# A change to a kernel

A Trainium2 kernel in raw Bass. Each change is traced through the code before it is run; then its result is given, and at the end why.

## The inputs

From the reference program:

~~~python
D_MODEL = 1024
BATCH = 1
SEQ = 256
DEPTH = 2
N_HEADS = 8
N_KV_HEADS = 2
HEAD_DIM = 64
GQA_GROUP = N_HEADS // N_KV_HEADS
WINDOW = 128
ATTN_BLOCK = WINDOW
Q_DIM = N_HEADS * HEAD_DIM
KV_DIM = N_KV_HEADS * HEAD_DIM
N_BUCKETS = 32
MAX_DISTANCE = 128
POOL_WINDOWS = (2, 4, 8, 16)
POOL_GROUPS = 4
POOL_GROUP_DIM = 128
POOL_DIM = POOL_GROUPS * POOL_GROUP_DIM
GMLP_CHUNK = 128
GMLP_GROUPS = 4
GMLP_DIM = 512
GMLP_GROUP_DIM = GMLP_DIM // GMLP_GROUPS
N_BRANCHES = 3
GATE_DIM = N_BRANCHES * D_MODEL
SPLIT_POINTS = (Q_DIM, Q_DIM + KV_DIM, Q_DIM + 2 * KV_DIM, Q_DIM + 2 * KV_DIM + POOL_DIM, Q_DIM + 2 * KV_DIM + POOL_DIM + GMLP_DIM, Q_DIM + 2 * KV_DIM + POOL_DIM + 2 * GMLP_DIM)
IN_DIM = Q_DIM + 2 * KV_DIM + POOL_DIM + 2 * GMLP_DIM + GATE_DIM
PEER_HEADS = 8
N_KEYS = 128
N_EXPERTS = N_KEYS * N_KEYS
PEER_TOPK = 16
PEER_QDIM = 256
PEER_HALF = PEER_QDIM // 2
PEER_BLOCK = 128
EPS = 1e-6
NEG_INF = -1e30
kernel_name = "hybrid_gated_swa_pool_gmlp_peer"
def setup_inputs(seed: int = 0) -> dict:
    key = jax.random.key(seed)
    ks = jax.random.split(key, 24)
    f32 = jnp.float32
    L, D = DEPTH, D_MODEL
    def nrm(k, shape, scale):
        return jax.random.normal(k, shape, f32) * scale
    return {
        "x": nrm(ks[0], (BATCH, SEQ, D), 1.0),
        "rel_bias": nrm(ks[1], (N_BUCKETS, N_HEADS), 0.5),
        "final_gain": 1.0 + nrm(ks[2], (D,), 0.02),
        "attn_norm_gain": 1.0 + nrm(ks[3], (L, D), 0.02),
        "w_in": nrm(ks[4], (L, D, IN_DIM), D ** -0.5),
        "b_gate": nrm(ks[5], (L, GATE_DIM), 0.02),
        "attn_sinks": nrm(ks[6], (L, N_HEADS), 0.5),
        "w_pool": nrm(ks[7], (L, POOL_GROUPS, POOL_GROUP_DIM, POOL_GROUP_DIM), POOL_GROUP_DIM ** -0.5),
        "pool_scale": 1.0 + nrm(ks[8], (L, POOL_DIM), 0.02),
        "gmlp_v_gain": 1.0 + nrm(ks[9], (L, GMLP_DIM), 0.02),
        "w_spatial": nrm(ks[10], (L, GMLP_GROUPS, GMLP_CHUNK, GMLP_CHUNK), GMLP_CHUNK ** -0.5),
        "b_spatial": 1.0 + nrm(ks[11], (L, GMLP_GROUPS, GMLP_CHUNK), 0.02),
        "w_branch_a": nrm(ks[12], (L, Q_DIM, D), Q_DIM ** -0.5),
        "w_branch_b": nrm(ks[13], (L, POOL_DIM, D), POOL_DIM ** -0.5),
        "w_branch_c": nrm(ks[14], (L, GMLP_DIM, D), GMLP_DIM ** -0.5),
        "w_out": nrm(ks[15], (L, D, D), D ** -0.5),
        "ffn_norm_gain": 1.0 + nrm(ks[16], (L, D), 0.02),
        "peer_w_query": nrm(ks[17], (L, D, PEER_HEADS * PEER_QDIM), D ** -0.5),
        "peer_sub_keys1": nrm(ks[18], (L, N_KEYS, PEER_HALF), PEER_HALF ** -0.5),
        "peer_sub_keys2": nrm(ks[19], (L, N_KEYS, PEER_HALF), PEER_HALF ** -0.5),
        "peer_expert_u": nrm(ks[20], (L, N_EXPERTS, D), D ** -0.5),
        "peer_expert_v": nrm(ks[21], (L, N_EXPERTS, D), PEER_HEADS ** -0.5),
    }
def setup_inputs(seed=0):
    import zlib
    import numpy as np
    out = dict(_drawn_inputs(seed))
    spreads = {}
    factors = {'final_gain': 2.777,
     'b_gate': 2.976,
     'attn_sinks': 4.851,
     'gmlp_v_gain': 3.179,
     'b_spatial': 2.674}
    for name, (base, spread) in spreads.items():
        noise = np.random.default_rng([zlib.crc32(name.encode()), seed]).standard_normal(out[name].shape)
        drawn = base * np.exp(spread * noise) if base else spread * noise
        out[name] = __import__('jax').numpy.asarray(drawn.astype(out[name].dtype))
    for name, factor in factors.items():
        out[name] = (out[name] * factor).astype(out[name].dtype)
    return out
~~~

## The kernel

This version passes the check below. Parts that the changes do not touch are left out, as marked.

~~~python
from contextlib import ExitStack
import numpy as np
import concourse.bass as bass
from concourse import mybir
F32 = mybir.dt.float32
F32R = mybir.dt.float32r
U32 = mybir.dt.uint32
ALU = mybir.AluOpType
ACT = mybir.ActivationFunctionType
AX = mybir.AxisListType
P = 128
D = 1024
KD = D // P
S = 256
TT = S // P
DEPTH = 2
HEADS, HD = 8, 64
QC = HEADS * HD // P
WINDOW = 128
BUCKETS, MAX_DIST = 32, 128
GROUPS = 4
POOL_WINDOWS = (2, 4, 8, 16)
PAD = 16
BR = 3
PH, TOPK, NK = 8, 16, 128
HALF_N = 512
EPS = 1e-6
NEG = -1e30
LOW = -3e38
TILE = 1024
RING = 4
STEPS = 4
BODY = 32
T_PARAM = 0
T_Q = T_PARAM + 2
T_K = T_Q + QC
T_V = T_K + 1
T_PZ = T_V + 1
T_GU = T_PZ + GROUPS
T_GV = T_GU + GROUPS
T_MIX = T_GV + 4
MIX_HALF = BR * 6
T_WO = T_MIX + 2 * MIX_HALF
T_WQ = T_WO + 8
T_PU = T_WQ + 2 * PH
PARKED = 40
HELD = 16
EARLY = PARKED + HELD
T_HU = T_PU + PARKED
T_PV = T_HU + HELD
T_HV = T_PV + PARKED
T_MU = T_HV + HELD
NT = T_PU + 2 * NK
assert T_PU % RING == 0 and PARKED % RING == 0 and NK % RING == 0 and RING == 4
MAIN = NK - EARLY
PER = BODY // KD
HIS = NT - 2 - HELD
LOP = T_PV + MAIN
TERMS = ((0, 0), (0, 1), (1, 0))
C_SK = 0
C_WPOOL = C_SK + 2 * NK
C_WSP = C_WPOOL + GROUPS * P
C_AGAIN = C_WSP + GROUPS * P
C_FGAIN = C_AGAIN + KD
C_BGATE = C_FGAIN + KD
C_PSCALE = C_BGATE + BR * KD
C_VGAIN = C_PSCALE + GROUPS
C_SINK = C_VGAIN + GROUPS
C_BSP = C_SINK + HEADS
C_END = C_BSP + GROUPS * P
assert C_END <= 2 * TILE
K_ID = 0
K_IOTA = K_ID + P
K_CINV = K_IOTA + P
K_TRIL = K_CINV + GROUPS * S
K_OH = K_TRIL + P
NDIST = 2 * P + P - 1
K_END = K_OH + NDIST
PLAN = (
# ... lines 80 to 85 left out
NG = len(PLAN)
NBANK = 8
NGV = sum(who == "V" for _, who in PLAN)
NGA = NG - NGV
NCHAIN = 59
NSCAL = 14
def taken_before(group):
    return (sum(who == "V" for _, who in PLAN[:group]), sum(who == "A" for _, who in PLAN[:group]))
def bank_of(group):
    late = first("h2T")
    return group % NBANK if group < late else 4 + (group - late) % 4
def last_in_bank(group):
    if group >= first("h2T"):
        return group - 4 if group - 4 >= first("h2T") else None
    return group - NBANK if group >= NBANK else None
def first(name):
    return [n for n, _ in PLAN].index(name)
def program(nc, x_in, stream, consts_in, rel_in, fgain_in, out):
    ctx = ExitStack()
    with ctx:
        def sb(name, shape, dt=F32):
            return ctx.enter_context(nc.sbuf_tensor(name, shape, dt))
        def sem(name):
            return ctx.enter_context(nc.semaphore(name))
# ... lines 110 to 118 left out
        coef = sb("coef", [P, 2, 2, S], F32R)
        assert nc.sbuf_base == coef_base + 4 * 2 * 2 * S
        ids = sb("ids", [P, 2 * P])
        stat = sb("stat", [P, 16])
        used = [0]
        def part(*shape, dt=F32, at=None):
            n = int(np.prod(shape))
            a = used[0] if at is None else at
            if at is None:
                used[0] += n
            v = area[:, a:a + n]
            if dt != F32:
                v = v.bitcast(dt)
            if len(shape) == 1:
                return v
            names = [f"a{i}" for i in range(len(shape))]
            return v.rearrange(f"p ({' '.join(names)}) -> p {' '.join(names)}", **dict(zip(names[1:], shape[1:])))
        def halves_part(name, *shape):
            a = used[0]
            used[0] = a + 2 * int(np.prod(shape))
            return nc.alloc_sbuf_tensor_at(name, [P, 2, *shape], F32R, offset=area_base + 4 * a)
        gates_t = area[:, :].rearrange("p (e t) -> p e t", t=S)
# ... lines 141 to 172 left out
        used[0] = 2 * TILE
        qqT = part(PH, 2, S)
        used[0] = max(used[0], PARKED * S)
# ... lines 176 to 187 left out
        sel = part(3, TT, P)
        used[0] = max(used[0], used_mix)
        assert used[0] <= S * NK, used[0]
        x_row = x[:, :, :].rearrange("p t d -> p (t d)")
        selT = x_row[:, 0:3 * S].rearrange("p (c t) -> p c t", c=3)
        onehot1 = x_row[:, 3 * S:7 * S].rearrange("p (s u k) -> p s u k", s=STEPS, u=2)
        onehot2 = nc.alloc_sbuf_tensor_at("onehot2", [P, STEPS, 2, NK], F32, offset=coef_base)
        bank = [ctx.enter_context(nc.psum_tensor(f"bank{i}", [P, HALF_N], F32)) for i in range(NBANK)]
        acc = bank[0:4]
        bank_g = bank[4:6]
        bank_u = bank[6:8]
# ... lines 199 to 202 left out
        scratch = nc.dram_tensor("rel_scratch", (HEADS, P, NDIST), F32).ap()
        held = nc.dram_tensor("held_blocks", (HELD, P, S), F32).ap()
        ident = ids[:, K_ID:K_ID + P]
# ... lines 206 to 208 left out
        loaded = [sem(f"loaded{i}") for i in range(RING)]
        tiles_used = sem("tiles_used")
# ... lines 211 to 221 left out
        lo_pool = sem("lo_pool")
        lo_vector = sem("lo_vector")
# ... lines 224 to 231 left out
        groups_done = sem("groups_done")
        taken_v = sem("taken_v")
        taken_a = sem("taken_a")
# ... lines 235 to 245 left out
        sel_ready = sem("sel_ready")
# ... lines 247 to 249 left out
        outer_done = sem("outer_done")
        table_ready = sem("table_ready")
        act_done = sem("act_done")
        parked_ready = sem("parked_ready")
        hi_pool = sem("hi_pool")
        held_stored = [sem(f"held_stored{i}") for i in range(2)]
        held_loaded = [sem(f"held_loaded{i}") for i in range(2)]
        product_ready = sem("product_ready")
        coef_hi = sem("coef_hi")
        coef_ready = sem("coef_ready")
# ... lines 260 to 263 left out
        NQ = S // 2
        NG4 = S // 4
        block = ctx.enter_context(nc.Block())
        @block.sync
        def _(sp):
# ... lines 269 to 271 left out
            sp.dma_start(relx[0:BUCKETS, :], rel_in).then_inc(rel_loaded, 16)
            def load(n, s, l):
                sp.dma_start(ring[:, s, :], stream[bass.ds(l * NT + n, 1)].rearrange("a p c -> (a p) c"))\
                    .then_inc(loaded[s], 16)
            for k in range(2):
                sp.sem_inc(held_stored[k], 16)
            with sp.Fori(0, DEPTH) as l:
                sp.wait_ge(lo_pool, l * LOP + 1)
                sp.wait_ge(lo_vector, l * NK + 1)
                for s in range(RING):
                    load(s, s, l)
                sp.wait_ge(params_ready, l + 1)
                sp.dma_start(maps, consts_in[:, K_CINV:K_OH]).then_inc(maps_loaded, 16)
                sp.wait_ge(rel_written, 16)
                sp.dma_start(bias, bass.AP(scratch.tensor, P - 1, [[NDIST - 1, P], [P * NDIST, HEADS], [1, 2 * P]]))\
                    .then_inc(bias_loaded, 16)
                with sp.Fori(1, T_HU // RING + 1) as r:
                    for s in range(RING):
                        sp.wait_ge(lo_pool, l * LOP + r * RING + (s - RING + 2))
                        load(r * RING + s, s, l)
                with sp.Fori(0, HELD // RING) as r:
                    for s in range(RING):
                        sp.wait_ge(act_done, l * NK + r * RING + (PARKED + s + 1))
                        sp.dma_start(held[bass.ds(r * RING + s, 1)].rearrange("a p t -> (a p) t"), act[:, s % 2, :])\
                            .then_inc(held_stored[s % 2], 16)
                        sp.wait_ge(lo_pool, l * LOP + r * RING + (T_HU + s + 2))
                        load(r * RING + (T_HU + RING + s), s, l)
                for k in range(2):
                    sp.wait_ge(held_stored[k], l * (16 * HELD // 2) + 16 * (HELD // 2 + 1))
                def reload(h, k):
                    sp.dma_start(act[:, k, :], held[bass.ds(h, 1)].rearrange("a p t -> (a p) t")).then_inc(held_loaded[k], 16)
                for k in range(2):
                    reload(k, k)
                with sp.Fori(0, PARKED // RING) as r:
                    for s in range(RING):
                        sp.wait_ge(lo_vector, l * NK + r * RING + (s + 2))
                        load(r * RING + (T_PV + RING + s), s, l)
                def load_held(r, s, more):
                    sp.wait_ge(lo_vector, l * NK + r * RING + (PARKED + s + 2))
                    load(r * RING + (T_HV + RING + s), s, l)
                    if more:
                        sp.wait_ge(coef_ready, l * NK + r * RING + (PARKED + s + 1))
                        reload(r * RING + (s + 2), s % 2)
                with sp.Fori(0, HELD // RING - 1) as r:
                    for s in range(RING):
                        load_held(r, s, True)
                for s in range(RING):
                    load_held(HELD // RING - 1, s, s < 2)
                for s in range(RING):
                    if s in (0, 1, 3):
                        sp.wait_ge(lo_pool, l * LOP + (T_PV + 1 + (1, 2, 0, 3)[s]))
                    else:
                        sp.wait_ge(lo_vector, l * NK + (EARLY + 2))
                    load(T_MU + RING + s, s, l)
                with sp.Fori(2, 2 * MAIN // RING) as r:
                    for s in range(RING):
                        if s % 2:
                            sp.wait_ge(lo_pool, l * LOP + r * 2 + (T_PV + 1 + (s - 1) // 2))
                        else:
                            sp.wait_ge(lo_vector, l * NK + r * 2 + (EARLY - 1 + s // 2))
                        load(r * RING + (T_MU + s), s, l)
            sp.wait_ge(x_ready, 4 * DEPTH + 4)
# ... lines 334 to 339 left out
        def _(pool):
            pool.memset(relx[BUCKETS:BUCKETS + 1, :], NEG).then_inc(rel_low, 1)
            pool.wait_ge(rel_low, 1)
            pool.wait_ge(rel_vector, 1)
            pool.dma_start(scratch, relv.unsqueeze(1).to_broadcast([HEADS, P, NDIST])).then_inc(rel_written, 16)
            pool.wait_ge(consts_loaded, 16)
            pool.sem_inc(lo_pool, 1)
            def subtract(s):
                pool.tensor_tensor(halves[:, s, 1, :], ring[:, s, :], halves[:, s, 0, :].bitcast(F32), ALU.subtract)\
                    .then_inc(lo_pool, 1)
            def low(n, s, l, before=0):
                pool.wait_ge(hi_done, l * HIS + n - (before + 1))
                subtract(s)
            with pool.Fori(0, DEPTH) as l:
                pool.wait_ge(params_ready, l + 1)
                pool.sem_inc(lo_pool, 2)
                low(2, 2, l)
                low(3, 3, l)
                pool.wait_ge(maps_loaded, l * 16 + 16)
                for g in range(GROUPS):
                    i = pool.tensor_tensor(wsp[:, g, :], par[:, C_WSP + g * P:C_WSP + (g + 1) * P], tril, ALU.mult)
                i.then_inc(wsp_ready, 1)
                with pool.Fori(1, T_HU // RING) as r:
                    for s in range(RING):
                        low(r * RING + s, s, l)
                with pool.Fori(0, HELD // RING) as r:
                    for s in range(RING):
                        n = r * RING + (T_HU + s)
                        pool.wait_ge(tiles_used, l * NT + n - (RING - 1))
                        pool.wait_ge(loaded[s], l * (16 * NT // RING) + (n - s) * (16 // RING) + 16)
                        pool.tensor_tensor(halves[:, s, 0, :], ring[:, s, :], stat[:, 12:13].to_broadcast([P, TILE]),
                                           ALU.mult).then_inc(hi_pool, 1)
                        pool.wait_ge(hi_pool, l * HELD + r * RING + (s + 1))
                        subtract(s)
                low(T_MU, 0, l, HELD)
                with pool.Fori(0, (MAIN - 1) // 2) as r:
                    low(r * 4 + (T_MU + 1), 1, l, HELD)
                    low(r * 4 + (T_MU + 3), 3, l, HELD)
                low(NT - 3, 1, l, HELD)
        @block.scalar
        def _(a):
# ... lines 381 to 383 left out
                def squares(i):
                    wait(i)
                    hf, t = divmod(i, TT)
                    h = slice(hf * HALF_N, (hf + 1) * HALF_N)
                    a.activation(hn[:, t, h], x[:, t, h], ACT.Square, accum_out=stat[:, 6 * hf + t:6 * hf + t + 1])\
                        .then_inc(scal, 1)
# ... lines 390 to 401 left out
            with a.Fori(0, DEPTH) as l:
                g = [0]
                next_tile = [2]
                def high(n, s):
                    a.wait_ge(loaded[s], l * (16 * NT // RING) + (n - s) * (16 // RING) + 16)
                    a.activation(halves[:, s, 0, :], ring[:, s, :], ACT.Copy).then_inc(hi_done, 1)
                def high_up_to(last):
                    while next_tile[0] <= last:
                        n = next_tile[0]
                        if n >= RING:
                            a.wait_ge(tiles_used, l * NT + (n - RING + 1))
                        high(n, n % RING)
                        next_tile[0] += 1
                def group(name):
                    while PLAN[g[0]][1] != "A":
                        g[0] += 1
                    assert PLAN[g[0]][0] == name, (PLAN[g[0]], name)
                    a.wait_ge(groups_done, l * NG + (g[0] + 1))
                    g[0] += 1
                    return bank[bank_of(g[0] - 1)]
                def high_rows(name):
                    for c in range(4):
                        n, t = divmod(c, TT)
                        a.wait_ge(taken_v, l * NGV + taken_before(first(name) + c + 1)[0])
                        a.activation(hT[:, 0, 4 * n:4 * n + 4, t * P:(t + 1) * P], turned[:, c], ACT.Copy)\
                            .then_inc(hi_rows, 1)
# ... lines 428 to 495 left out
                for h in range(PH):
                    high_up_to(T_WQ + 2 * h + 1 + 3)
                    b = group("qq")
                    a.activation(qqT[:, h], b[:, :].rearrange("p (c t) -> p c t", c=2), ACT.Copy).then_inc(taken_a, 1)
                for n in range(8):
                    b = group("score")
                    a.activation(row[:, n // 4, 2 * (n % 4):2 * (n % 4) + 2].rearrange("p h c k -> p (h c k)"),
                                 b[:, :], ACT.Copy).then_inc(taken_a, 1)
                def gelu(o, s):
                    a.activation(o, bank_u[s][:, 0:S], ACT.Gelu_apprx_tanh).then_inc(act_done, 1)
                high_up_to(T_PU + RING - 1)
                a.activation(stat[:, 13:14], one, ACT.Gelu_apprx_tanh)
                def park(b, s):
                    gelu(gates_t[:, bass.ds(b, 1), :].rearrange("p e t -> p (e t)"), s % 2)
                with a.Fori(0, PARKED // RING - 1) as r:
                    for s in range(RING):
                        a.wait_ge(tiles_used, l * NT + r * RING + (T_PU + s + 1))
                        high(r * RING + (T_PU + RING + s), s)
                        park(r * RING + s, s)
                for s in range(RING):
                    a.wait_ge(tiles_used, l * NT + (T_HU - RING + s + 1))
                    park(PARKED - RING + s, s)
                a.wait_ge(shifted_ready, l + 1)
                a.activation(sel[:, 2], sel[:, 2], ACT.Exp).then_inc(gexp_ready, 1)
                for t in range(TT):
                    b = group("sel")
                    a.activation(selT[:, :, t * P:(t + 1) * P], b[:, 0:3 * P].rearrange("p (c t) -> p c t", c=3),
                                 ACT.Copy).then_inc(taken_a, 1)
                a.wait_ge(taken_a, l * NGA + NGA)
                a.activation(stat[:, 13:14], one, ACT.Gelu_apprx_tanh)
                with a.Fori(0, NQ // BODY) as j:
                    def square(q):
                        if q >= STEPS:
                            a.wait_ge(outer_done, l * NQ + j * BODY + (q - STEPS + 1))
                        a.activation(onehot1[:, q % STEPS, 1, :], iota, ACT.Square,
                                     bias=selT[:, 0, bass.ds(j * (2 * BODY) + (2 * q + 1), 1)], scale=-1.0)\
                            .then_inc(square_done, 1)
                    def onehot(q):
                        a.wait_ge(square_done, l * NQ + j * BODY + (q + 1))
                        rows = onehot1[:, q % STEPS, 1, :]
                        a.activation(rows, rows, ACT.Relu, bias=one, scale=-4.0).then_inc(onehot_ready, 1)
                    def table(g4):
                        a.wait_ge(outer_done, l * NQ + j * BODY + 2 * (g4 + 1))
                        a.activation(gates_t[:, PARKED:, bass.ds(j * (2 * BODY) + 4 * g4, 4)],
                                     bank_g[g4 % 2][:, :].rearrange("p (t e) -> p e t", t=4)[:, PARKED:, :], ACT.Copy)\
                            .then_inc(table_ready, 1)
                    def hold(i):
                        a.wait_ge(tiles_used, l * NT + j * PER + (T_HU + i + 1))
                        a.wait_ge(held_stored[i % 2], l * (16 * HELD // 2) + j * (16 * PER // 2) + 16 * (i // 2 + 1))
                        gelu(act[:, i % 2, :], i % 2)
# ... lines 546 to 560 left out
                with a.Fori(0, EARLY // RING) as r:
                    for s in range(RING):
                        a.wait_ge(tiles_used, l * NT + r * RING + (T_PV + s + 1))
                        high(r * RING + (T_PV + RING + s), s)
                def main(p, s, block=None, last=False):
                    a.wait_ge(tiles_used, l * NT + p + (T_MU + 1))
                    if not last:
                        high(p + (T_MU + RING), s)
                    if block is not None:
                        k = 1 if s == 1 else 0
                        a.wait_ge(coef_ready, l * NK + block - 1)
                        gelu(act[:, k, :], k)
                main(0, 0, EARLY)
# ... lines 574 to 585 left out
        def _(v):
# ... lines 587 to 593 left out
            with v.Fori(0, DEPTH) as l:
                links = [1]
                def link(ins):
                    links[0] += 1
                    ins.then_inc(chain, 1)
                    v.wait_ge(chain, l * NCHAIN + links[0])
                g = [0]
                def group(name):
                    while PLAN[g[0]][1] != "V":
                        g[0] += 1
                    assert PLAN[g[0]][0] == name, (PLAN[g[0]], name)
                    v.wait_ge(groups_done, l * NG + (g[0] + 1))
                    g[0] += 1
                    return bank[bank_of(g[0] - 1)]
                def halve(halves, full):
                    link(v.tensor_copy(halves[0], full))
                    return v.tensor_tensor(halves[1], full, halves[0].bitcast(F32), ALU.subtract)
# ... lines 611 to 623 left out
                def rstd(n, at, to):
                    v.wait_ge(root_ready, l * 3 + n)
                    v.reciprocal(stat[:, to:to + 2], stat[:, at:at + 2]).then_inc(rstd_ready, 1)
                    v.wait_ge(rstd_ready, l * 3 + n)
                def diagonals():
                    for t in range(TT):
                        i = v.tensor_scalar(diag[:, t, :], ident, stat[:, 4 + t:5 + t], None, ALU.mult)
                    i.then_inc(diag_ready, 1)
# ... lines 632 to 726 left out
                def then_search(ins):
                    links[0] += 1
                    ins.then_inc(chain, 1)
                    v.wait_ge(chain, l * NCHAIN + links[0])
                    v.memset(stat[:, 14:15], 0.0)
# ... lines 732 to 786 left out
                for t in range(TT):
                    i = v.tensor_tensor(gate[:, t], gate[:, t], gs[:, t].unsqueeze(2).to_broadcast([P, PH, TOPK]), ALU.mult)
                i.then_inc(sel_ready, 1)
                with v.Fori(0, NQ // BODY) as j:
                    v.wait_ge(taken_a, l * NGA + NGA)
                    v.wait_ge(act_done, l * NK + PARKED)
                    def onehots(q):
                        s = q % STEPS
                        if q >= STEPS:
                            v.wait_ge(outer_done, l * NQ + j * BODY + (q - STEPS + 1))
                        for u in range(2):
                            key1, key2, weight = (selT[:, c, bass.ds(j * (2 * BODY) + (2 * q + u), 1)] for c in range(3))
                            if u == 0:
                                v.tensor_scalar(onehot1[:, s, 0, :], iota, key1, None, ALU.is_equal)
                            i = v.tensor_scalar(onehot2[:, s, u, :], iota, key2, weight, ALU.is_equal, ALU.mult)
                        i.then_inc(onehots_ready, 1)
                    def gate_parked(g4):
                        v.wait_ge(table_ready, l * NG4 + j * (BODY // 2) + (g4 + 1))
                        place = gates_t[:, 0:PARKED, bass.ds(j * (2 * BODY) + 4 * g4, 4)]
                        v.tensor_tensor(place, bank_g[g4 % 2][:, :].rearrange("p (t e) -> p e t", t=4)[:, 0:PARKED, :],
                                        place, ALU.mult).then_inc(parked_ready, 1)
                    for q in range(BODY):
                        onehots(q)
                        if q % 2 == 0 and q >= 4:
                            gate_parked(q // 2 - 2)
                    gate_parked(BODY // 2 - 2)
                    gate_parked(BODY // 2 - 1)
                def low(b, n, s):
                    v.wait_ge(hi_done, l * HIS + n - (HELD + 1))
                    v.tensor_tensor(halves[:, s, 1, :], ring[:, s, :], halves[:, s, 0, :].bitcast(F32), ALU.subtract)\
                        .then_inc(lo_vector, 1)
                def parked(b, k, s, reuse):
                    low(b, b + T_PV, s)
                    if reuse:
                        v.wait_ge(tiles_used, l * NT + b + (T_PV - 1))
                    full = gates_t[:, bass.ds(b, 1), :].rearrange("p e t -> p (e t)")
                    v.tensor_copy(coef[:, k, 0, :], full).then_inc(coef_hi, 1)
                    v.wait_ge(coef_hi, l * NK + b + 1)
                    v.tensor_tensor(coef[:, k, 1, :], full, coef[:, k, 0, :].bitcast(F32), ALU.subtract)\
                        .then_inc(coef_ready, 1)
                v.wait_ge(parked_ready, l * NG4 + NG4)
                for b in range(RING):
                    parked(b, b % 2, b % RING, b >= 2)
                with v.Fori(1, PARKED // RING) as r:
                    for s in range(RING):
                        parked(r * RING + s, s % 2, s, True)
                def gated(b, k, n, s, used_at, held=False):
                    low(b, n, s)
                    if held:
                        v.wait_ge(held_loaded[k], l * (16 * HELD // 2) + (b - (PARKED + k)) * (16 // 2) + 16)
                    else:
                        v.wait_ge(act_done, l * NK + b + 1)
                    full = act[:, k, :]
                    v.tensor_tensor(full, full, gates_t[:, bass.ds(b, 1), :].rearrange("p e t -> p (e t)"),
                                    ALU.mult).then_inc(product_ready, 1)
                    v.wait_ge(product_ready, l * (NK - PARKED) + b - (PARKED - 1))
                    v.wait_ge(tiles_used, l * NT + used_at)
                    v.tensor_copy(coef[:, k, 0, :], full).then_inc(coef_hi, 1)
                    v.wait_ge(coef_hi, l * NK + b + 1)
                    v.tensor_tensor(coef[:, k, 1, :], full, coef[:, k, 0, :].bitcast(F32), ALU.subtract)\
                        .then_inc(coef_ready, 1)
                with v.Fori(0, HELD // RING) as r:
                    for s in range(RING):
                        b = r * RING + (PARKED + s)
# ... lines 851 to 857 left out
                gated(NK - 1, 1, NT - 1, 3, NT - 3)
                v.wait_ge(tiles_used, l * NT + NT)
                for hf in range(2):
                    for t in range(TT):
# ... lines 862 to 864 left out
            v.wait_ge(root_ready, 3 * DEPTH + 1)
            v.reciprocal(stat[:, 4:6], stat[:, 2:4]).then_inc(rstd_ready, 1)
            v.wait_ge(fgain_loaded, 16)
            v.wait_ge(rstd_ready, 3 * DEPTH + 1)
# ... lines 869 to 872 left out
        def _(pe):
            pe.wait_ge(consts_loaded, 16)
            pe.wait_ge(rel_loaded, 32)
            pe.wait_ge(rel_low, 1)
            pe.matmul(bank[0][0:HEADS, 0:NDIST], relx, oh, start=True, stop=True).then_inc(rel_product, 1)
            pe.wait_ge(rel_vector, 1)
            with pe.Fori(0, DEPTH) as l:
                g = [0]
                def group(name):
                    assert PLAN[g[0]][0] == name, (PLAN[g[0]], name)
                    prev = last_in_bank(g[0])
                    if prev is not None:
                        tv, ta = taken_before(prev + 1)
                        if PLAN[prev][1] == "V":
                            pe.wait_ge(taken_v, l * NGV + tv)
                        else:
                            pe.wait_ge(taken_a, l * NGA + ta)
                    g[0] += 1
                    return bank[bank_of(g[0] - 1)]
                def tile(n, k):
                    pe.wait_ge(lo_pool, l * LOP + n + 2)
                    return halves[:, n % RING].rearrange("p h (k c) -> p h k c", k=k)
                def product(o, stationary, moving, begin=True, end=True):
                    for n, (a, b) in enumerate(TERMS):
                        i = pe.matmul(o, stationary[a], moving[b], start=begin and n == 0, stop=end and n == len(TERMS) - 1)
                        first_of = i if n == 0 else first_of
                    return first_of, i
                def columns(n, o, second=None):
                    w = tile(n, KD)
                    for k in range(KD):
                        if second is not None and k == KD // 2:
                            pe.wait_ge(scaled, second)
                        one, i = product(o, (w[:, 0, k], w[:, 1, k]), (hT[:, 0, k], hT[:, 1, k]), k == 0, k == KD - 1)
                        if k == 0:
                            one.then_inc(tiles_used, 1)
                    return i
                def transpose_rows(name):
                    for n in range(2):
                        for t in range(TT):
                            b = group(name)
                            for k in range(4):
                                i = pe.matmul(b[:, k * P:(k + 1) * P], x[:, t, (4 * n + k) * P:(4 * n + k + 1) * P],
                                              diag[:, t, :], start=True, stop=True)
                            i.then_inc(groups_done, 1)
# ... lines 917 to 1065 left out
                def u_product(s, k, opens=False, chunks=range(KD)):
                    w = halves[:, s].rearrange("p h (k c) -> p h k c", k=KD)
                    for c in chunks:
                        one, i = product(bank_u[k][:, 0:S], (w[:, 0, c], w[:, 1, c]), (hT[:, 0, c], hT[:, 1, c]), c == 0,
                                         c == KD - 1)
                        if opens and c == 0:
                            one.then_inc(tiles_used, 1)
                    if chunks[-1] == KD - 1:
                        i.then_inc(tiles_used, 1)
                def v_product(b, s, k):
                    pe.wait_ge(lo_vector, l * NK + b + 2)
                    pe.wait_ge(coef_ready, l * NK + b + 1)
                    for t in range(TT):
                        for a, e in TERMS:
                            for hf in range(2):
                                i = pe.matmul(acc[2 * t + hf][:, :], coef[:, k, a, t * P:(t + 1) * P],
                                              halves[:, s, e, hf * HALF_N:(hf + 1) * HALF_N], start=False, stop=True,
                                              skip_group_check=True)
                    i.then_inc(tiles_used, 1)
                pe.wait_ge(taken_a, l * NGA + NGA - 2)
                for s in range(RING):
                    pe.wait_ge(lo_pool, l * LOP + (T_PU + s + 2))
                    if s >= 2:
                        pe.wait_ge(act_done, l * NK + (s - 1))
                    u_product(s, s % 2, opens=s == 0)
                with pe.Fori(1, PARKED // RING) as r:
                    for s in range(RING):
                        pe.wait_ge(lo_pool, l * LOP + r * RING + (T_PU + s + 2))
                        pe.wait_ge(act_done, l * NK + r * RING + (s - 1))
                        u_product(s, s % 2)
                pe.wait_ge(sel_ready, l + 1)
                for t in range(TT):
                    b = group("sel")
                    for c in range(3):
                        i = pe.transpose(b[:, c * P:(c + 1) * P], sel[:, c, t, :], ident)
                    i.then_inc(groups_done, 1)
                assert g[0] == NG
                with pe.Fori(0, NQ // BODY) as j:
                    for q in range(BODY):
                        s, g4 = q % STEPS, q // 2
                        pe.wait_ge(onehots_ready, l * NQ + j * BODY + (q + 1))
                        pe.wait_ge(onehot_ready, l * NQ + j * BODY + (q + 1))
                        if q % 2 == 0 and g4 >= 2:
                            pe.wait_ge(parked_ready, l * NG4 + j * (BODY // 2) + (g4 - 1))
                        for u in range(2):
                            o = (2 * q + u) % 4 * NK
                            i = pe.matmul(bank_g[g4 % 2][:, o:o + NK], onehot1[:, s, u, :], onehot2[:, s, u, :],
                                          start=True, stop=True)
                        i.then_inc(outer_done, 1)
                        if q % 2 == 0:
                            continue
                        block_of, c = q // KD, q % KD - 1
                        if c == 0:
                            pe.wait_ge(lo_pool, l * LOP + j * PER + (T_HU + block_of + 2))
                            pe.wait_ge(act_done, l * NK + j * PER + (PARKED + block_of - 1))
                        u_product(block_of, block_of % 2, chunks=[c, c + 1])
                with pe.Fori(0, EARLY // RING) as r:
                    for s in range(RING):
                        v_product(r * RING + s, s, s % 2)
                def u_main(b, s, k):
                    pe.wait_ge(lo_pool, l * LOP + b + (T_PV - EARLY + 2))
                    pe.wait_ge(act_done, l * NK + b - 1)
                    u_product(s, k)
# ... lines 1129 to 1160 left out
    def cols(w, c0, n):
        return w[:, c0:c0 + n * P].reshape(KD, P, n, P).transpose(2, 1, 0, 3).reshape(n, P, TILE)
# ... lines 1163 to 1203 left out
def kernel(**inputs):
# ... lines 1205 to 1215 left out
    args = [nc.dram_tensor(f"in_{n}", a.shape, mybir.dt.from_np(a.dtype), kind="ExternalInput").ap()
            for n, a in arrays.items()]
    out = nc.dram_tensor("out_y", (1, S, D), F32, kind="ExternalOutput").ap()
# ... lines 1219 to 1222 left out
~~~

## The check

Each version is built for the chip and then run in the instruction-level simulator with its race detector on. The run must end, and the outputs must be finite and agree with the reference within bounds. A version can fail by a data race, a semaphore race, a deadlock, NaN or inf, wrong values, a read of memory that it has not written, or a refusal by the build. The simulator fills memory that was never written with NaN and refuses most reads of bytes that still belong to an earlier tile.

## Change 1, to the kernel above

~~~diff
--- before.py
+++ after.py
@@ -172,7 +172,6 @@
         used_mix = used[0]
         used[0] = 2 * TILE
         qqT = part(PH, 2, S)
-        used[0] = max(used[0], PARKED * S)
         row = part(TT, PH, 2, NK)
         val = part(TT, PH, 2, TOPK)
         idx = part(TT, PH, 2, TOPK, dt=U32)
@@ -201,7 +200,7 @@
         relv = act_row[0:HEADS, HEADS:HEADS + NDIST]
         oh = area[0:BUCKETS + 1, S * NK - NDIST:S * NK]
         scratch = nc.dram_tensor("rel_scratch", (HEADS, P, NDIST), F32).ap()
-        held = nc.dram_tensor("held_blocks", (HELD, P, S), F32).ap()
+        held = nc.dram_tensor("held_blocks", (EARLY, P, S), F32).ap()
         ident = ids[:, K_ID:K_ID + P]
         iota = ids[:, K_IOTA:K_IOTA + P]
         cinv = maps[:, 0:GROUPS * S].rearrange("p (g t) -> p g t", g=GROUPS)
@@ -250,7 +249,6 @@
         outer_done = sem("outer_done")
         table_ready = sem("table_ready")
         act_done = sem("act_done")
-        parked_ready = sem("parked_ready")
         hi_pool = sem("hi_pool")
         held_stored = [sem(f"held_stored{i}") for i in range(2)]
         held_loaded = [sem(f"held_loaded{i}") for i in range(2)]
@@ -282,41 +280,50 @@
                     load(s, s, l)
                 sp.wait_ge(params_ready, l + 1)
                 sp.dma_start(maps, consts_in[:, K_CINV:K_OH]).then_inc(maps_loaded, 16)
+                for s in range(RING):
+                    sp.wait_ge(lo_pool, l * LOP + (s + 2))
+                    load(RING + s, s, l)
                 sp.wait_ge(rel_written, 16)
                 sp.dma_start(bias, bass.AP(scratch.tensor, P - 1, [[NDIST - 1, P], [P * NDIST, HEADS], [1, 2 * P]]))\
                     .then_inc(bias_loaded, 16)
-                with sp.Fori(1, T_HU // RING + 1) as r:
+                with sp.Fori(2, T_PU // RING + 1) as r:
                     for s in range(RING):
                         sp.wait_ge(lo_pool, l * LOP + r * RING + (s - RING + 2))
                         load(r * RING + s, s, l)
-                with sp.Fori(0, HELD // RING) as r:
+                def store(b, k):
+                    sp.wait_ge(act_done, l * NK + b + 1)
+                    sp.dma_start(held[bass.ds(b, 1)].rearrange("a p t -> (a p) t"), act[:, k, :])\
+                        .then_inc(held_stored[k], 16)
+                def load_behind(r, s):
+                    sp.wait_ge(lo_pool, l * LOP + r * RING + (T_PU + s + 2))
+                    load(r * RING + (T_PU + RING + s), s, l)
+                for s in range(RING):
+                    load_behind(0, s)
+                    if s >= 2:
+                        store(s - 2, s % 2)
+                with sp.Fori(1, EARLY // RING) as r:
                     for s in range(RING):
-                        sp.wait_ge(act_done, l * NK + r * RING + (PARKED + s + 1))
-                        sp.dma_start(held[bass.ds(r * RING + s, 1)].rearrange("a p t -> (a p) t"), act[:, s % 2, :])\
-                            .then_inc(held_stored[s % 2], 16)
-                        sp.wait_ge(lo_pool, l * LOP + r * RING + (T_HU + s + 2))
-                        load(r * RING + (T_HU + RING + s), s, l)
+                        load_behind(r, s)
+                        store(r * RING + (s - 2), s % 2)
                 for k in range(2):
-                    sp.wait_ge(held_stored[k], l * (16 * HELD // 2) + 16 * (HELD // 2 + 1))
-                def reload(h, k):
-                    sp.dma_start(act[:, k, :], held[bass.ds(h, 1)].rearrange("a p t -> (a p) t")).then_inc(held_loaded[k], 16)
+                    store(EARLY - 2 + k, k)
+                for k in range(2):
+                    sp.wait_ge(held_stored[k], l * (8 * EARLY) + 16 * (EARLY // 2 + 1))
+                def reload(b, k):
+                    sp.dma_start(act[:, k, :], held[bass.ds(b, 1)].rearrange("a p t -> (a p) t")).then_inc(held_loaded[k], 16)
                 for k in range(2):
                     reload(k, k)
-                with sp.Fori(0, PARKED // RING) as r:
+                def load_v(r, s, more):
+                    sp.wait_ge(lo_vector, l * NK + r * RING + (s + 2))
+                    load(r * RING + (T_PV + RING + s), s, l)
+                    if more:
+                        sp.wait_ge(coef_ready, l * NK + r * RING + (s + 1))
+                        reload(r * RING + (s + 2), s % 2)
+                with sp.Fori(0, EARLY // RING - 1) as r:
                     for s in range(RING):
-                        sp.wait_ge(lo_vector, l * NK + r * RING + (s + 2))
-                        load(r * RING + (T_PV + RING + s), s, l)
-                def load_held(r, s, more):
-                    sp.wait_ge(lo_vector, l * NK + r * RING + (PARKED + s + 2))
-                    load(r * RING + (T_HV + RING + s), s, l)
-                    if more:
-                        sp.wait_ge(coef_ready, l * NK + r * RING + (PARKED + s + 1))
-                        reload(r * RING + (s + 2), s % 2)
-                with sp.Fori(0, HELD // RING - 1) as r:
-                    for s in range(RING):
-                        load_held(r, s, True)
+                        load_v(r, s, True)
                 for s in range(RING):
-                    load_held(HELD // RING - 1, s, s < 2)
+                    load_v(EARLY // RING - 1, s, s < 2)
                 for s in range(RING):
                     if s in (0, 1, 3):
                         sp.wait_ge(lo_pool, l * LOP + (T_PV + 1 + (1, 2, 0, 3)[s]))
@@ -341,6 +348,7 @@
             pool.memset(relx[BUCKETS:BUCKETS + 1, :], NEG).then_inc(rel_low, 1)
             pool.wait_ge(rel_low, 1)
             pool.wait_ge(rel_vector, 1)
+            pool.wait_ge(loaded[RING - 1], 16)
             pool.dma_start(scratch, relv.unsqueeze(1).to_broadcast([HEADS, P, NDIST])).then_inc(rel_written, 16)
             pool.wait_ge(consts_loaded, 16)
             pool.sem_inc(lo_pool, 1)
@@ -501,28 +509,29 @@
                     b = group("score")
                     a.activation(row[:, n // 4, 2 * (n % 4):2 * (n % 4) + 2].rearrange("p h c k -> p (h c k)"),
                                  b[:, :], ACT.Copy).then_inc(taken_a, 1)
-                def gelu(o, s):
-                    a.activation(o, bank_u[s][:, 0:S], ACT.Gelu_apprx_tanh).then_inc(act_done, 1)
+                def gelu(k):
+                    a.activation(act[:, k, :], bank_u[k][:, 0:S], ACT.Gelu_apprx_tanh).then_inc(act_done, 1)
+                def park(r, s):
+                    a.wait_ge(tiles_used, l * NT + r * RING + (T_PU + s + 1))
+                    a.wait_ge(held_stored[s % 2], l * (8 * EARLY) + r * (8 * RING) + 16 * (s // 2 + 1))
+                    gelu(s % 2)
                 high_up_to(T_PU + RING - 1)
                 a.activation(stat[:, 13:14], one, ACT.Gelu_apprx_tanh)
-                def park(b, s):
-                    gelu(gates_t[:, bass.ds(b, 1), :].rearrange("p e t -> p (e t)"), s % 2)
                 with a.Fori(0, PARKED // RING - 1) as r:
                     for s in range(RING):
                         a.wait_ge(tiles_used, l * NT + r * RING + (T_PU + s + 1))
                         high(r * RING + (T_PU + RING + s), s)
-                        park(r * RING + s, s)
-                for s in range(RING):
-                    a.wait_ge(tiles_used, l * NT + (T_HU - RING + s + 1))
-                    park(PARKED - RING + s, s)
+                        park(r, s)
                 a.wait_ge(shifted_ready, l + 1)
                 a.activation(sel[:, 2], sel[:, 2], ACT.Exp).then_inc(gexp_ready, 1)
-                for t in range(TT):
-                    b = group("sel")
-                    a.activation(selT[:, :, t * P:(t + 1) * P], b[:, 0:3 * P].rearrange("p (c t) -> p c t", c=3),
-                                 ACT.Copy).then_inc(taken_a, 1)
+                for s in range(RING):
+                    if s == RING - 1:
+                        for t in range(TT):
+                            b = group("sel")
+                            a.activation(selT[:, :, t * P:(t + 1) * P], b[:, 0:3 * P].rearrange("p (c t) -> p c t", c=3),
+                                         ACT.Copy).then_inc(taken_a, 1)
+                    park(PARKED // RING - 1, s)
                 a.wait_ge(taken_a, l * NGA + NGA)
-                a.activation(stat[:, 13:14], one, ACT.Gelu_apprx_tanh)
                 with a.Fori(0, NQ // BODY) as j:
                     def square(q):
                         if q >= STEPS:
@@ -536,13 +545,13 @@
                         a.activation(rows, rows, ACT.Relu, bias=one, scale=-4.0).then_inc(onehot_ready, 1)
                     def table(g4):
                         a.wait_ge(outer_done, l * NQ + j * BODY + 2 * (g4 + 1))
-                        a.activation(gates_t[:, PARKED:, bass.ds(j * (2 * BODY) + 4 * g4, 4)],
-                                     bank_g[g4 % 2][:, :].rearrange("p (t e) -> p e t", t=4)[:, PARKED:, :], ACT.Copy)\
+                        a.activation(gates_t[:, :, bass.ds(j * (2 * BODY) + 4 * g4, 4)],
+                                     bank_g[g4 % 2][:, :].rearrange("p (t e) -> p e t", t=4), ACT.Copy)\
                             .then_inc(table_ready, 1)
                     def hold(i):
                         a.wait_ge(tiles_used, l * NT + j * PER + (T_HU + i + 1))
-                        a.wait_ge(held_stored[i % 2], l * (16 * HELD // 2) + j * (16 * PER // 2) + 16 * (i // 2 + 1))
-                        gelu(act[:, i % 2, :], i % 2)
+                        a.wait_ge(held_stored[i % 2], l * (8 * EARLY) + j * (8 * PER) + (8 * PARKED + 16 * (i // 2 + 1)))
+                        gelu(i % 2)
                     for q in range(BODY):
                         if q % 2 == 0 and q >= 4:
                             table(q // 2 - 2)
@@ -569,7 +578,7 @@
                     if block is not None:
                         k = 1 if s == 1 else 0
                         a.wait_ge(coef_ready, l * NK + block - 1)
-                        gelu(act[:, k, :], k)
+                        gelu(k)
                 main(0, 0, EARLY)
                 with a.Fori(0, MAIN // 2 - 2) as r:
                     main(r * 4 + 1, 1, r * 2 + (EARLY + 1))
@@ -789,7 +798,6 @@
                 i.then_inc(sel_ready, 1)
                 with v.Fori(0, NQ // BODY) as j:
                     v.wait_ge(taken_a, l * NGA + NGA)
-                    v.wait_ge(act_done, l * NK + PARKED)
                     def onehots(q):
                         s = q % STEPS
                         if q >= STEPS:
@@ -800,54 +808,31 @@
                                 v.tensor_scalar(onehot1[:, s, 0, :], iota, key1, None, ALU.is_equal)
                             i = v.tensor_scalar(onehot2[:, s, u, :], iota, key2, weight, ALU.is_equal, ALU.mult)
                         i.then_inc(onehots_ready, 1)
-                    def gate_parked(g4):
-                        v.wait_ge(table_ready, l * NG4 + j * (BODY // 2) + (g4 + 1))
-                        place = gates_t[:, 0:PARKED, bass.ds(j * (2 * BODY) + 4 * g4, 4)]
-                        v.tensor_tensor(place, bank_g[g4 % 2][:, :].rearrange("p (t e) -> p e t", t=4)[:, 0:PARKED, :],
-                                        place, ALU.mult).then_inc(parked_ready, 1)
                     for q in range(BODY):
                         onehots(q)
-                        if q % 2 == 0 and q >= 4:
-                            gate_parked(q // 2 - 2)
-                    gate_parked(BODY // 2 - 2)
-                    gate_parked(BODY // 2 - 1)
                 def low(b, n, s):
                     v.wait_ge(hi_done, l * HIS + n - (HELD + 1))
                     v.tensor_tensor(halves[:, s, 1, :], ring[:, s, :], halves[:, s, 0, :].bitcast(F32), ALU.subtract)\
                         .then_inc(lo_vector, 1)
-                def parked(b, k, s, reuse):
-                    low(b, b + T_PV, s)
-                    if reuse:
-                        v.wait_ge(tiles_used, l * NT + b + (T_PV - 1))
-                    full = gates_t[:, bass.ds(b, 1), :].rearrange("p e t -> p (e t)")
-                    v.tensor_copy(coef[:, k, 0, :], full).then_inc(coef_hi, 1)
-                    v.wait_ge(coef_hi, l * NK + b + 1)
-                    v.tensor_tensor(coef[:, k, 1, :], full, coef[:, k, 0, :].bitcast(F32), ALU.subtract)\
-                        .then_inc(coef_ready, 1)
-                v.wait_ge(parked_ready, l * NG4 + NG4)
-                for b in range(RING):
-                    parked(b, b % 2, b % RING, b >= 2)
-                with v.Fori(1, PARKED // RING) as r:
-                    for s in range(RING):
-                        parked(r * RING + s, s % 2, s, True)
                 def gated(b, k, n, s, used_at, held=False):
                     low(b, n, s)
                     if held:
-                        v.wait_ge(held_loaded[k], l * (16 * HELD // 2) + (b - (PARKED + k)) * (16 // 2) + 16)
+                        v.wait_ge(held_loaded[k], l * (8 * EARLY) + (b - k) * 8 + 16)
                     else:
                         v.wait_ge(act_done, l * NK + b + 1)
                     full = act[:, k, :]
                     v.tensor_tensor(full, full, gates_t[:, bass.ds(b, 1), :].rearrange("p e t -> p (e t)"),
                                     ALU.mult).then_inc(product_ready, 1)
-                    v.wait_ge(product_ready, l * (NK - PARKED) + b - (PARKED - 1))
+                    v.wait_ge(product_ready, l * NK + b + 1)
                     v.wait_ge(tiles_used, l * NT + used_at)
                     v.tensor_copy(coef[:, k, 0, :], full).then_inc(coef_hi, 1)
                     v.wait_ge(coef_hi, l * NK + b + 1)
                     v.tensor_tensor(coef[:, k, 1, :], full, coef[:, k, 0, :].bitcast(F32), ALU.subtract)\
                         .then_inc(coef_ready, 1)
-                with v.Fori(0, HELD // RING) as r:
+                with v.Fori(0, EARLY // RING) as r:
+                    v.wait_ge(table_ready, l * NG4 + NG4)
                     for s in range(RING):
-                        b = r * RING + (PARKED + s)
+                        b = r * RING + s
                         gated(b, s % 2, b + T_PV, s, b + (T_PV - 1), held=True)
                 gated(EARLY, 0, T_MU + 2, 2, T_MU - 1)
                 gated(EARLY + 1, 1, T_MU + 4, 0, T_MU)
@@ -1088,25 +1073,30 @@
                     if s >= 2:
                         pe.wait_ge(act_done, l * NK + (s - 1))
                     u_product(s, s % 2, opens=s == 0)
-                with pe.Fori(1, PARKED // RING) as r:
+                def parked(r, s):
+                    pe.wait_ge(lo_pool, l * LOP + r * RING + (T_PU + s + 2))
+                    pe.wait_ge(act_done, l * NK + r * RING + (s - 1))
+                    u_product(s, s % 2)
+                with pe.Fori(1, PARKED // RING - 1) as r:
                     for s in range(RING):
-                        pe.wait_ge(lo_pool, l * LOP + r * RING + (T_PU + s + 2))
-                        pe.wait_ge(act_done, l * NK + r * RING + (s - 1))
-                        u_product(s, s % 2)
-                pe.wait_ge(sel_ready, l + 1)
-                for t in range(TT):
-                    b = group("sel")
-                    for c in range(3):
-                        i = pe.transpose(b[:, c * P:(c + 1) * P], sel[:, c, t, :], ident)
-                    i.then_inc(groups_done, 1)
-                assert g[0] == NG
+                        parked(r, s)
+                for s in range(RING):
+                    if s == RING - 1:
+                        pe.wait_ge(sel_ready, l + 1)
+                        for t in range(TT):
+                            b = group("sel")
+                            for c in range(3):
+                                i = pe.transpose(b[:, c * P:(c + 1) * P], sel[:, c, t, :], ident)
+                            i.then_inc(groups_done, 1)
+                        assert g[0] == NG
+                    parked(PARKED // RING - 1, s)
                 with pe.Fori(0, NQ // BODY) as j:
                     for q in range(BODY):
                         s, g4 = q % STEPS, q // 2
                         pe.wait_ge(onehots_ready, l * NQ + j * BODY + (q + 1))
                         pe.wait_ge(onehot_ready, l * NQ + j * BODY + (q + 1))
                         if q % 2 == 0 and g4 >= 2:
-                            pe.wait_ge(parked_ready, l * NG4 + j * (BODY // 2) + (g4 - 1))
+                            pe.wait_ge(table_ready, l * NG4 + j * (BODY // 2) + (g4 - 1))
                         for u in range(2):
                             o = (2 * q + u) % 4 * NK
                             i = pe.matmul(bank_g[g4 % 2][:, o:o + NK], onehot1[:, s, u, :], onehot2[:, s, u, :],
~~~

### Trace

**Step 1. The diff, hunk by hunk.**
- `used[0] = max(used[0], PARKED * S)` is removed, so `row`, `val`, `idx` and `sel` sit lower in `area`.
- `held` grows from `HELD` to `EARLY` blocks in DRAM.
- `parked_ready` is removed.
- SP: tiles 4 to 7 load ahead of the `rel_written` wait. `store`, `load_behind`, `reload` and `load_v` replace the old loops (semaphores `loaded`, `held_stored`, `held_loaded`).
- Pool: `pool.wait_ge(loaded[RING - 1], 16)` is added before the scratch DMA.
- ACT: `park` writes `act[:, k]` instead of `gates_t`. The `sel` copies move before the last park. `table` copies all 128 key columns.
- DVE: `gate_parked`, the old `parked` and one `act_done` wait go. `gated` serves all 56 early blocks.
- PE: the `sel` transposes move before the last parked product. The outer products wait on `table_ready`.

**Step 2. Constants.** `T_WQ` = 64, `T_PU` = 80, `T_HU` = 120, `T_PV` = 136, `T_HV` = 176, `T_MU` = 192, `NT` = 336. `EARLY` = 56, `MAIN` = 72, `LOP` = 208, `HIS` = 318.

**Step 3. Area layout.** Does a lowered `row` or `sel` overlap something live? Parks no longer write `gates_t[:, 0:40]`, which was the 10240 floats that the removed `max` protected. The first writer of `gates_t` after the search is `table`, behind `a.wait_ge(taken_a, l * NGA + NGA)`. That covers the ACT reads of both `sel` groups, which follow the PE transposes of `sel`. The overlap with `gates_t` is ordered. `used_mix` and some parts between are left out, so the sum is not formed.

**Step 4. SP stores.** Is `held_stored[k]` counted correctly? It starts at 16. Per layer each k gets 28 stores, 448 = `8 * EARLY`. `park(0, 0)` needs 16, the initial value. `park(0, 2)` needs 32, store 0. `park(9, 3)` needs 9·32 + 32 = 320, which is 16 plus 19 stores, for blocks 1, 3, ..., 37. Block 39 may then overwrite block 37. `hold(0)` needs 320 + 16 = 336, which is 20 stores, the last being block 38. The final wait is 16·29 = 464 = 16 + 448. All stores precede the reloads, so the counts close.

**Step 5. Does the SP order stall the U stream?** SP loads tile 84 + m and then stores block m − 2. Loading needs the low half of tile 80 + m, whose high half, for m from 4 to 39, ACT makes in iteration m − 4, ahead of `park` of block m − 4. That park needs store m − 6, issued long before. Store m − 2 needs only `park` of m − 2, which needs store m − 4. No cycle is found there.

**Step 6. Reloads.** `held_loaded[k]` gains 28·16 = 448 per layer. Block 0 waits 16, block 2 waits 32, block 55 waits 54·8 + 16 = 448. `reload(2, 0)` follows `coef_ready` ≥ 1, after block 0's last read of `act`. The tail reloads blocks 54 and 55 only, from `s < 2`. `product_ready` now counts all NK blocks, and the wait `l * NK + b + 1` matches. This closes.

**Step 7. Moved `sel`.** PE does parked products 36, 37, 38, then both `sel` groups, then 39. ACT does parks 36, 37, 38, then copies `sel`, then park 39. PE product 38 needs `act_done` 37, and product 39 needs 38, both before the block. `sel_ready` comes from DVE behind `gexp_ready`, which ACT raises before park 36. No cycle. The `sel` banks depend on `PLAN`, which is left out, but `bank_of` and `group` are unchanged and cover the group order.

**Step 8. `table_ready`.** PE reuses `bank_g[g4 % 2]` at g4 after `table_ready` ≥ g4 − 1, meaning table g4 − 2 is complete, and that is now the bank's only reader. DVE waits for all `NG4` = 64 before reading `gates_t`. The removed `act_done` wait guarded the parked gates, which are gone. This closes.

**Step 9. The new Pool wait.** Who increments `loaded[3]` first? The printed producer is `load`, with `.then_inc(loaded[s], 16)`, and the first for slot 3 is `load(3, 3, 0)` in SP's layer loop. SP reaches it only past `sp.wait_ge(lo_pool, l * LOP + 1)`, which at l = 0 asks for 1. Who makes `lo_pool` 1? Pool's order is now: `wait_ge(rel_vector, 1)`, `wait_ge(loaded[RING - 1], 16)`, the scratch DMA, `wait_ge(consts_loaded, 16)`, then `pool.sem_inc(lo_pool, 1)`. Every other printed increment of `lo_pool` is later still on Pool's queue, behind `params_ready`, which needs tiles.

**Step 10. Could a left-out line break this cycle?** Count `lo_pool` in a layer: 2 from `sem_inc`, 2 for tiles 2 and 3, 29·4 = 116, 16 held, 1 + 35·2 + 1 = 72 main. The sum is 208 = `LOP`. With the initial 1, tile 2 is ready at 4, exactly `tile`'s `n + 2`. An extra increment elsewhere would make all these waits early by one, so none exists.

The same holds for `loaded[3]`. ACT's wait for tile 3 is 0 + 16, and the layer base is 16·84 = 1344 for 84 tiles, one increment of 16 each. An extra 16 would let ACT read tile 3 before it landed. The left-out SP lines feed `consts_loaded` and `rel_loaded` style counts and cannot feed slot 3 without breaking the passing counts.

**Step 11. Progress elsewhere.** Pool stops before `sem_inc(lo_pool, 1)`. SP stops before its first tile load. Engine queues run in program order for such waits, so Pool cannot skip ahead to the increment. PE, ACT and DVE then run out of tiles. The Trainium skill's page "Debugging Trainium Hangs" lists an unsatisfiable set of semaphore waits as a cause of a kernel-level hang, which is this shape.

**Step 12. Weighing.** The remaining changes close in their counts. The Pool–SP cycle is met in layer 0 on every schedule: SP holds tile 3 until `lo_pool` ≥ 1, while Pool holds that increment until tile 3 has landed. It comes before any reordered work in the U and V phases could matter. The forecast is a deadlock near the start of the run.

Verdict before the run: it deadlocks (chance of passing: 3 in 100).

### Result

The version deadlocked.

~~~text
DeadlockException: Deadlock detected!
simulate(): machine quiescent with 7 timeline(s) still parked — deadlock:
  Core 0: SP waits for PL, PL waits for SP.
  The program has branches, so an instruction said to be still to come may never run.
  Core 0: SP is stuck at I-8287 (FusedRegOps, just before kernel.py:272): lo_pool (Sem116) is 0 and must be >= 1. PL I-629 (EventSemaphore, just after kernel.py:352) would add 1, but comes 1 instruction after I-627, where PL is stuck; 15 more instructions would add to it.
  Core 0: PL is stuck at I-627 (DMACopy, kernel.py:352): loaded3 (Sem103) is 0 and must be >= 16. SP I-105 (DMACopy, kernel.py:272) would add 16, but comes 8 instructions after I-8287, where SP is stuck; 8 more instructions would add to it.
  Core 0: ACT is stuck at I-848 (Activation, kernel.py:439): loaded0 (Sem100) is 0 and must be >= 16. SP I-84 (DMACopy, kernel.py:272) would add 16, but comes 2 instructions after I-8287, where SP is stuck; 8 more instructions would add to it.
  Core 0: PE is stuck at I-4757 (EventSemaphore, just before kernel.py:899): params_ready (Sem114) is 0 and must be >= 1. ACT I-854 (EventSemaphore, just before kernel.py:415) would add 1, but comes 3 instructions after I-848, where ACT is stuck.
  Core 0: DVE is stuck at I-8432 (FusedRegOps, just before kernel.py:624): params_ready (Sem114) is 0 and must be >= 1. ACT I-854 (EventSemaphore, just before kernel.py:415) would add 1, but comes 3 instructions after I-848, where ACT is stuck.
~~~

## Trying a fix

Steps 9 and 10 found this: SP I-8287 sees `lo_pool` at 0 of 1, and PL I-627 sees `loaded3` at 0 of 16. The repair moves `pool.sem_inc(lo_pool, 1)` ahead of the new wait, which keeps the scratch DMA behind the first tiles.

~~~diff
--- before.py
+++ after.py
@@ -349,8 +349,8 @@
             pool.wait_ge(rel_low, 1)
             pool.wait_ge(rel_vector, 1)
+            pool.wait_ge(consts_loaded, 16)
+            pool.sem_inc(lo_pool, 1)
             pool.wait_ge(loaded[RING - 1], 16)
             pool.dma_start(scratch, relv.unsqueeze(1).to_broadcast([HEADS, P, NDIST])).then_inc(rel_written, 16)
-            pool.wait_ge(consts_loaded, 16)
-            pool.sem_inc(lo_pool, 1)
             def subtract(s):
                 pool.tensor_tensor(halves[:, s, 1, :], ring[:, s, :], halves[:, s, 0, :].bitcast(F32), ALU.subtract)\
~~~

Pool now raises `lo_pool` to 1 before it needs tile 3, so SP can load tiles 0 to 3 and Pool can issue the scratch DMA. The second load of slot 3 needs `lo_pool` at 5, which Pool reaches only after its wait. Totals do not change. The deadlock may have hidden a fault in the moved parts of `area` or in the new store order, but their counts close, so a pass is likely. Chance of passing: 84 in 100.

The patched version failed with a data race.

~~~text
RaceCondition: Single-core race (core 0)
WRITE(x) without proper synchronization with prior op READ(x) which is PE instruction #3052, but this WRITE is only synchronized with PE instructions through #3045.
Prior Instruction I-7921 :  PE Matmult wait:S[table_ready]>=R[PE_tmp_7918] out=[dt.float32@bank4_set:[[512, 128], [1, 128]]] in=[dt.float32@onehot2_53_set:[[1024, 128], [1, 128]], dt.float32@x_set+768:[[2048, 128], [1, 128]]] start_tensor_calc=True stop_tensor_calc=True tile_size=(128, 128) tile_position=(0, 0) 
[cut]
~~~

### A second try, on top of the first

The first fault is gone: the run passes the start and shows another fault that the deadlock hid. The message is cut before it names the writer. The prior read is a PE matmul of `onehot1` slot 0 at `x_set+768` into `bank4`. It fits q = 28: six matmuls of `u_product` separate #3045, the end of q = 27, from #3052. In `onehots`, q = 31 waits for `outer_done` through q = 27, and q = 0 to 3 of the next `j` wait for nothing. The removed `gate_parked(BODY // 2 - 1)` ordered them, since its `table_ready` wait stood behind all 32 outer products. A repair must close each body on DVE before slots 0 to 3 are rewritten. A `table_ready` wait there also restores the order of the `bank_g` reads before the next body's matmuls; `onehot2` shares the cure.

~~~diff
--- before.py
+++ after.py
@@ -811,4 +811,5 @@
                     for q in range(BODY):
                         onehots(q)
+                    v.wait_ge(table_ready, l * NG4 + j * (BODY // 2) + BODY // 2)
                 def low(b, n, s):
                     v.wait_ge(hi_done, l * HIS + n - (HELD + 1))
~~~

Table 15 of a body waits for `outer_done` of all 32 products, so the wait orders the next writes to both one-hot tiles after their last reads. The sixteenth count comes from ACT within the same body, and no later table can start before DVE goes on, so neither a deadlock nor a semaphore race should follow. The remaining risk is a further race in the reused `area` or in the left-out ACT lines. Chance of passing: 83 in 100.

The patched version passed the check.

The run confirms both patches together, in the simulator's order and not on a chip. The second cures the race but orders more than needed: slot reuse needs only the product four earlier, while DVE now waits for all 32 and table 15 at the end of each trip, as it did before change 1. Table 15's call is in left-out lines; the wait could not pass without it. "wait for nothing" overlooks `v.wait_ge(taken_a, l * NGA + NGA)`, which orders no product. The order of the `bank_g` reads had not been lost, so "restores" is too strong: PE's first product of a trip waits for `onehot_ready`, which ACT raises for that trip only after the tables of the trip before in its own queue. The `table_ready` wait ahead of `gated` is now redundant.

## Why change 1 failed

An increment placed behind a wait in one queue cannot help to satisfy that wait. This comes from the code's queue order and the message. Before change 1, nothing ahead of `pool.sem_inc(lo_pool, 1)` on Pool needed a tile load, so SP was always let through. A chip would hang too, because the same semaphores bind it. The skill page "Debugging Trainium Hangs" names an unsatisfiable set of semaphore waits as a cause; not run there.

The second fault has its own rule: a slot that one engine reads and another writes, and that is reused across the trips of a loop, needs its last reader of one trip ordered before its first write in the next, by a wait anywhere ahead of that write or by a chain of waits. The guard `if q >= STEPS` leaves out the first four steps of each trip. Before the change the last `gate_parked` of the trip before stood in for it, although its visible purpose was to gate the parked blocks.

The trace in hindsight. Step 9 decided the first run by listing Pool's order and finding the `lo_pool` increment behind the new wait, and the forecast of a deadlock was right. Step 8's "This closes" and Step 12's "The remaining changes close in their counts" are false. `gate_parked` also held DVE at the end of each trip of `j` until the trip's outer products were done. Without it, DVE enters the second trip having waited only for `outer_done` 28, while slot 0 is still read by product 28, which raises the count to 29. Slots 0 to 3 of `onehot1` and `onehot2` are open in this way. The first try's forecast looked for a hidden fault only in `area` and in the store order; its run showed the race in the one-hot slots, outside both. Its "their counts close" also went too far for `area`, whose sum Step 3 had not formed.

The recount holds: 2 + 2 + 116 + 16 + 72 = 208 for `lo_pool`, 16·84 = 1344 for `loaded[3]`, and 320 for `park(9, 3)`. Step 10 argued around left-out lines from these counts, and the first message settles it: both semaphores stand at 0. Step 3 left the area sum unformed, and Step 7 rested on unseen `PLAN` entries and unseen DVE lines for `sel_ready`. The deadlocked run reached none of the moved code, though its build had passed the asserts on `used[0]` and on `PLAN`. The patched version ran to the end and passed, which bears out the moved parts of `area`, the store and reload counts and the moved `sel` groups together, though it tests none of them alone.

To carry over. When a wait is added before an existing increment on one queue, follow the awaited semaphore to its first producer in the first loop trip, and check that this producer does not itself need that increment. When a wait is removed from a loop, check also what it ordered across the edge between two trips.
